# A change to a kernel

A Trainium2 kernel in Tile. Each change is traced through the code before it is run; then its result is given, and at the end why.

## The inputs

From the reference program:

~~~python
D_MODEL = 1024
BATCH = 1
SEQ = 2048
DEPTH = 2
HEAD_DIM = 64
N_HEADS = D_MODEL // HEAD_DIM
MEM_LEN = 256
MEM_HEADS = 4
SB_HEADS = (N_HEADS - MEM_HEADS) // 2
DIFF_HEADS = (N_HEADS - MEM_HEADS) // 2
DIFF_QK_DIM = HEAD_DIM // 2
DIFF_V_DIM = 2 * DIFF_QK_DIM
SWA_Q_HEADS = N_HEADS - MEM_HEADS
SWA_KV_HEADS = SWA_Q_HEADS // 4
SWA_GROUP = SWA_Q_HEADS // SWA_KV_HEADS
WINDOW = 128
BLOCK = 128
ROPE_THETA = 500000.0
ROPE_FRACTION = 4
MIX_WIDTH = N_HEADS * HEAD_DIM
DEEPNORM_ALPHA = (2 * DEPTH) ** 0.25
DEEPNORM_BETA = (8 * DEPTH) ** -0.25
LN_EPS = 1e-5
NEG_BIG = -1e30
N_EVEN = (DEPTH + 1) // 2
N_ODD = DEPTH // 2
EVEN_WIDTHS = (SB_HEADS * HEAD_DIM, SB_HEADS * HEAD_DIM, SB_HEADS * HEAD_DIM,
               DIFF_HEADS * 2 * DIFF_QK_DIM, DIFF_HEADS * 2 * DIFF_QK_DIM, DIFF_HEADS * DIFF_V_DIM,
               MEM_HEADS * HEAD_DIM, MIX_WIDTH)
EVEN_VALUE_SLOTS = (2, 5)
ODD_VALUE_SLOTS = (2,)
EVEN_IN = sum(EVEN_WIDTHS)
ODD_IN = sum(ODD_WIDTHS)
def setup_inputs(seed: int = 0) -> dict:
    key = jax.random.key(seed)
    ks = jax.random.split(key, 16)
    def nrm(k, shape, std):
        return std * jax.random.normal(k, shape, jnp.float32)
    fan = D_MODEL ** -0.5
    x = nrm(ks[0], (BATCH, SEQ, D_MODEL), 1.0)
    mem = nrm(ks[1], (BATCH, MEM_LEN, D_MODEL), 1.0)
    offsets = jax.random.randint(ks[2], (BATCH, 1), 0, 4096, dtype=jnp.int32)
    positions = offsets + jnp.arange(SEQ, dtype=jnp.int32)[None, :]
    memkv_scale = jnp.concatenate([jnp.ones((MEM_HEADS * HEAD_DIM,), jnp.float32),
                                   jnp.full((MEM_HEADS * HEAD_DIM,), DEEPNORM_BETA, jnp.float32)])
    out_std = MIX_WIDTH ** -0.5 * DEEPNORM_BETA
    return {
        'x': x,
        'mem': mem,
        'positions': positions,
        'w_in_even': nrm(ks[3], (N_EVEN, D_MODEL, EVEN_IN), fan) * _col_scale(EVEN_WIDTHS, EVEN_VALUE_SLOTS),
        'w_memkv_even': nrm(ks[4], (N_EVEN, D_MODEL, 2 * MEM_HEADS * HEAD_DIM), fan) * memkv_scale,
        'diff_lambda_even': nrm(ks[5], (N_EVEN, 4, DIFF_QK_DIM), 0.1),
        'diff_subln_even': 1.0 + nrm(ks[6], (N_EVEN, DIFF_V_DIM), 0.02),
        'w_out_even': nrm(ks[7], (N_EVEN, MIX_WIDTH, D_MODEL), out_std),
        'ln_g_even': 1.0 + nrm(ks[8], (N_EVEN, D_MODEL), 0.02),
        'ln_b_even': nrm(ks[9], (N_EVEN, D_MODEL), 0.02),
        'w_in_odd': nrm(ks[10], (N_ODD, D_MODEL, ODD_IN), fan) * _col_scale(ODD_WIDTHS, ODD_VALUE_SLOTS),
        'w_memkv_odd': nrm(ks[11], (N_ODD, D_MODEL, 2 * MEM_HEADS * HEAD_DIM), fan) * memkv_scale,
        'sinks_odd': nrm(ks[12], (N_ODD, SWA_Q_HEADS), 0.5),
        'w_out_odd': nrm(ks[13], (N_ODD, MIX_WIDTH, D_MODEL), out_std),
        'ln_g_odd': 1.0 + nrm(ks[14], (N_ODD, D_MODEL), 0.02),
        'ln_b_odd': nrm(ks[15], (N_ODD, D_MODEL), 0.02),
    }
def setup_inputs(seed=0):
    import zlib
    import numpy as np
    out = dict(_drawn_inputs(seed))
    spreads = {}
    factors = {'mem': 7.758,
     'w_memkv_even': 8.0,
     'diff_lambda_even': 8.0,
     'diff_subln_even': 8.0,
     'ln_g_even': 3.0,
     'ln_b_even': 2.848,
     'w_memkv_odd': 8.0,
     'sinks_odd': 64.0,
     'w_out_odd': 3.693,
     'ln_g_odd': 8.247,
     'ln_b_odd': 8.228}
    for name, (base, spread) in spreads.items():
        noise = np.random.default_rng([zlib.crc32(name.encode()), seed]).standard_normal(out[name].shape)
        drawn = base * np.exp(spread * noise) if base else spread * noise
        out[name] = jnp.asarray(drawn.astype(out[name].dtype))
    for name, factor in factors.items():
        out[name] = (out[name] * factor).astype(out[name].dtype)
    return out
~~~

## The kernel

This version passes the check below. Parts that the changes do not touch are left out, as marked.

~~~python
import math
from contextlib import ExitStack, contextmanager
import concourse.bass as bass
import concourse.tile as tile
from concourse import mybir
F32 = mybir.dt.float32
F32R = mybir.dt.float32r
BF16 = mybir.dt.bfloat16
I32 = mybir.dt.int32
AF = mybir.ActivationFunctionType
ALU = mybir.AluOpType
AX = mybir.AxisListType
S = 2048
D = 1024
P = 128
NB = S // P
TC = 512
NT = S // TC
NEG = -1e30
ALPHA = 4.0 ** 0.25
# ... lines 21 to 42 left out
class PinnedCore:
    def __init__(self, nc, tc, engines=("tensor", "vector", "scalar", "gpsimd")):
        for e in ("sync", "tensor", "vector", "scalar", "gpsimd"):
            setattr(self, e, Pinned(getattr(nc, e), tc) if e in engines else getattr(nc, e))
class Net:
    def __init__(self, ctx, tc, ins, out):
# ... lines 49 to 52 left out
        self.sb = ctx.enter_context(tc.tile_pool(name="sb", bufs=1))
        self.dr = ctx.enter_context(tc.tile_pool(name="dr", bufs=1, space=bass.MemoryType.DRAM))
        self.n = 0
        self.turns = {}
    def nm(self, base):
        self.n += 1
        return f"{base}_{self.n}"
    @contextmanager
    def phase(self, bufs, banks):
        old = getattr(self, "state", None)
        with ExitStack() as ctx:
# ... lines 64 to 71 stand in the diff
        width = {"big": 2048, "wo": 1024, "row": 2176, "ks": 2048, "ex": 2048,  "w": 1024, "rx": 1024, "gb": 1024, "kv": 2048, "cs": 1024, "vg": 1024}.get(tag, 512)
        n, pool = self.state[0][tag]
        return pool.tile([P, width] if shape is None else shape, dt, tag=tag, bufs=n, name=self.nm(tag))
    def psum(self, tag, shape=None):
        n, pool = self.state[1][tag]
        return pool.tile([P, 512] if shape is None else shape, F32, tag=tag, bufs=n, name=self.nm("ps" + tag))
    def tiny(self, w=8, dt=F32, tag="tiny", bufs=12):
        return self.sb.tile([P, w], dt, tag=tag, bufs=bufs, name=self.nm(tag))
    def dma(self, out, in_):
        out, in_ = (x.bitcast(F32) if x.dtype == F32R else x for x in (out, in_))
        self.nc.sync.dma_start(out, in_)
    def turn(self, key, pattern):
        k = self.turns.get(key, 0)
        self.turns[key] = k + 1
        return pattern[k % len(pattern)]
    def evac(self, out, in_, pattern="AV"):
        if self.turn(pattern, pattern) == "A":
            self.nc.scalar.copy(out, in_)
        else:
            self.nc.vector.tensor_copy(out, in_)
    def consts(self):
        nc, sb = self.nc, self.sb
        self.ident = sb.tile([P, P], F32, name="ident")
        self.dma(self.ident, self.i["consts"][0])
        self.identb = sb.tile([P, P], BF16, name="identb")
        nc.vector.tensor_copy(self.identb, self.ident)
        self.m_strict = sb.tile([P, P], BF16, name="m_strict")
        self.m_band = sb.tile([P, 2 * P], BF16, name="m_band")
        for k, dst in ((1, self.m_strict), (2, self.m_band[:, :P]), (3, self.m_band[:, P:])):
            t = self.t("c2")
# ... lines 102 to 111 left out
        nc.vector.tensor_copy(self.fold, self.ident[:, :64])
        nc.vector.tensor_add(self.fold, self.fold, self.ident[:, 64:])
        self.mhalf = sb.tile([P, 8], F32, name="mhalf")
        nc.vector.memset(self.mhalf, -0.5)
        dl = self.t("c2")
        self.dma(dl[:, :128], self.i["dl"].partition_broadcast(P))
        pr = self.t("c2")[:, :64]
# ... lines 119 to 122 left out
        ex = self.tiny(2)
        nc.scalar.activation(ex, sm, AF.Exp)
        self.nlam = sb.tile([P, 1], F32, name="nlam")
        nc.vector.tensor_sub(self.nlam, ex[:, 1:2], ex[:, 0:1])
# ... lines 127 to 132 left out
        self.sink = sb.tile([P, 12], F32, name="sink")
        self.dma(self.sink, self.i["sinks"].partition_broadcast(P))
    def rope_tables(self, k, sink):
        nc = self.nc
        for t in range(NT):
            posi = self.t("c2", I32)
# ... lines 139 to 151 left out
    def wtile(self, src):
        nc = self.nc
        raw = self.t("w")
        self.dma(raw, src)
        hi = self.t("w", F32R)
        lo = self.t("w", F32R)
# ... lines 158 to 160 left out
    def split(self, raw, tag):
        nc = self.nc
        hi, lo = self.t(tag, F32R), self.t(tag, F32R)
        nc.scalar.copy(hi, raw)
        nc.vector.tensor_sub(lo, raw, hi.bitcast(F32))
        return hi, lo
    def load_x(self, then):
        nc = self.nc
        self.xs = []
        for t in range(NT):
            row = []
            for h in range(2):
                hi, lo = self.t("big", F32R), self.t("big", F32R)
                n = 1024 if t or h else 512
                for c in range(0, 2048, n):
                    raw = self.t("w")[:, :n]
# ... lines 177 to 183 left out
    def xpart(self, t, c, k, sl=slice(0, 512)):
# ... lines 185 to 187 left out
        ps = self.psum("mm")
# ... lines 189 to 194 left out
    def spill_parts(self, ps, dst, t, scale=None):
        nc = self.nc
        hi = self.t("c2", F32R)
        lo = self.t("c2", F32R)
# ... lines 199 to 206 left out
    def rope(self, ps, cs, sn, shuf, t):
        nc = self.nc
        sl = slice(t * TC, (t + 1) * TC)
# ... lines 210 to 217 left out
    def layer1_proj(self):
        nc, dr = self.nc, self.dr
        W = self.i["we"]
# ... lines 221 to 230 left out
        self.om = dr.tile([2, P, S], F32, name="om")
        self.v1 = dr.tile([NB, P, 768], F32, name="v1")
        self.silu = [dr.tile([P, S], F32, name=f"silu{f}") for f in range(6)]
        self.m1 = dr.tile([8, P, S], F32, name="m1")
        self.mq = dr.tile([2, NT, P, 2, TC], F32R, name="mq")
# ... lines 236 to 241 left out
        next(kvs)
        rows = [18, 19, 1, 4, 2, 5]
        for t in range(NT):
            for w, dst in zip(ws, (self.sbq[0], self.sbk[0])):
                self.spill_parts(self.proj_t(w, t), dst, t)
            if t == 2:
                nxt = self.wtile(W[rows[0]])
            if t == 3:
                next(kvs)
        for k, dst in enumerate((0, 1, self.sbq[1], self.sbk[1], self.sbq[2], self.sbk[2])):
            w = nxt
            for t in range(NT):
                ps = self.proj_t(w, t)
                if k < 2:
                    q = self.t("c2")
                    nc.scalar.mul(q, ps, 0.125)
                    for hh in range(2):
                        qs = self.t("c2", F32R)
                        self.qstack_head(qs, q, hh)
                        self.dma(self.mq[dst, t, :, hh], qs)
                    next(tables)
                else:
                    self.spill_parts(ps, dst, t)
                    next(side)
                if t == 1:
                    nxt = self.wtile(W[rows[k + 1]]) if k < 5 else self.vtile(0)
                if t == 2 and k > 1 or t % 2 and k < 2 and k + t < 4:
                    next(kvs)
            if k == 1:
                side = self.memory(*self.mkv)
                kvs = self.memkv(self.i["wmo"], mem, False)
                next(kvs)
# ... lines 274 to 276 left out
        for _ in side:
            pass
        self.nc = plain
        self.ropes = [[self.t("w") for _ in range(2)] for _ in range(2)]
# ... lines 281 to 284 left out
        for p in range(3):
            for base, dst in ((9, self.dfq), (12, self.dfk)):
                w = nxt
                for t in range(NT):
                    if t == 2:
                        nxt = self.wtile(W[12 + p if base == 9 else 10 + p]) if base == 9 or p < 2 else None
                    r = self.rope(self.proj_t(w, t), *self.ropes[t // 2], SHUF_D, t % 2)
                    hi = self.t("c2", F32R)
                    lo = self.t("c2", F32R)
                    nc.scalar.copy(hi, r)
# ... lines 295 to 302 stand in the diff
            def store(t, ab, ang):
                nc.scalar.activation(ang, ang, AF.Sin)
                nc.scalar.activation(ab, ab, AF.Sin, bias=self.halfpi, scale=-1.0)
                self.dma(dst[0, :, t * TC:(t + 1) * TC], ab)
                self.dma(dst[1, :, t * TC:(t + 1) * TC], ang)
            return store
        yield from self.rope_tables(0, sink(self.rope1))
        yield from self.rope_tables(1, sink(self.rope2))
    def vtile(self, g):
        wv = []
        for c in range(0, 8, 4):
            raw, hi, lo = self.t("w", F32, [P, 4, 256]), self.t("w", F32R, [P, 4, 256]), self.t("w", F32R, [P, 4, 256])
            self.dma(raw, self.i["wv"][g, :, c:c + 4, :])
            self.nc.scalar.copy(hi, raw)
            self.nc.gpsimd.tensor_sub(lo, raw, hi.bitcast(F32))
            wv.append((hi, lo))
        return wv
    def values(self, g, ws, side):
        nc = self.nc
        wv = ws[0]
        for b in range(NB):
            ps = self.psum("mm")
            k = 0
            for c in range(8):
                for x_, w_ in ((0, 0), (0, 1), (1, 0)):
                    lhs = self.xpart(b // 4, c, x_, slice((b % 4) * P, (b % 4 + 1) * P))
                    nc.tensor.matmul(ps[:, :256], lhs, wv[c // 4][w_][:, c % 4, :], start=(k == 0), stop=(k == 23))
                    k += 1
            v = self.t("c2")
            self.evac(v[:, :256], ps[:, :256])
            self.dma(self.v1[b, :, 256 * g:256 * g + 256], v[:, :256])
            if b % 3 == 2:
                next(side, None)
            if b == 8:
                ws[0] = self.vtile(g + 1) if g < 2 else self.wtile(self.i["we"][9])
    def dup_parts(self, hi, lo, src, hh):
        nc = self.nc
        me, ot = slice(64 * hh, 64 * hh + 64), slice(64 - 64 * hh, 128 - 64 * hh)
        nc.scalar.copy(hi[me], src[me])
        nc.vector.tensor_sub(lo[me], src[me], hi[me].bitcast(F32))
        nc.scalar.copy(hi[ot], hi[me].bitcast(F32))
        nc.vector.tensor_copy(lo[ot], lo[me].bitcast(F32))
    def load_mem(self):
        mem = [self.t("w", F32, [P, 4, 256]) for _ in range(2)]
# ... lines 347 to 349 left out
    def memkv(self, W, mem, keep):
# ... lines 351 to 353 left out
        def load(f):
            w = self.t("w", F32, [P, 8, P])
            self.dma(w, W[f].rearrange("p (c f) -> p c f", c=8))
            return w
        nxt = load(0)
        for f in range(4):
            yield
            w, nxt = nxt, load(f + 1) if f < 3 else None
            if f < 2:
                ps = self.psum("mm")
# ... lines 364 to 366 left out
                for hh in range(2):
                    h_ = m[:, hh] if keep else self.t("c2", F32R, [P, 2, 256])
# ... lines 369 to 382 left out
    def tblocks(self, blocks, pattern="AV"):
        ps = self.psum("tp")
# ... lines 385 to 390 left out
    def softmax_pair(self, z, e, n0, sink=False):
# ... lines 392 to 420 left out
    def load_qstack(self, src, t):
        qs = self.t("qs", F32R, [P, 2, 2, 512])
# ... lines 423 to 428 left out
    def stick_breaking(self):
        nc = self.nc
        for p in range(3):
            if p == 0:
                qs = self.load_qstack(self.sbq[p], NT - 1)
# ... lines 434 to 441 left out
            for t in range(NT - 1, -1, -1):
                if p or t < NT - 1:
                    qs = self.load_qstack(self.sbq[p], t)
                sl = self.load_silu(self.silu[p], t)
                pv = self.psum("pv")
                for qi in range(3, -1, -1):
# ... lines 448 to 453 left out
                    for c in range(qb // 4, -1, -1):
# ... lines 455 to 457 left out
                        for hh in range(2):
# ... lines 459 to 466 left out
                            nc.scalar.activation(w[:, :m], z[:, :m], AF.Sigmoid, scale=0.125)
                            nc.scalar.activation(z[:, :m], z[:, :m], AF.Sigmoid, scale=-0.125)
# ... lines 469 to 473 left out
                            eng = nc.gpsimd if self.turn("mul", "PPPPV") == "P" else nc.vector
                            eng.tensor_mul(w[:, :m], w[:, :m], prr[:, lo:hi])
                            ws.append(w)
                        wT = [self.tblocks([w[:, j * P:(j + 1) * P] for j in range(m // P)]) for w in ws]
                        for j in range(m // P):
                            blk = c * 4 + j
                            for hh in range(2):
                                nc.tensor.matmul(pv[64 * hh:64 * hh + 64, qcol], vp[:, blk, 64 * hh:64 * hh + 64],
                                                 wT[hh][:, j * P:(j + 1) * P],
                                                 start=(hi == n and j == 0), stop=(c == 0 and j == m // P - 1))
                mt = self.t("c2")
                nc.vector.tensor_mul(mt, pv, sl)
                self.dma(self.m1[p, :, t * TC:(t + 1) * TC], mt)
    def differential(self):
        nc = self.nc
        self.nc = PinnedCore(nc, self.tc)
# ... lines 490 to 492 left out
        exps, pend, tail = [], [], []
        for c in range(NT - 1, -1, -1):
            self.load_dk(0, c)
        for c in range(NT):
# ... lines 497 to 500 left out
        def mixed(a, b):
            order = sorted([((i + 0.5) / len(a), 0, i) for i in range(len(a))] + [((i + 0.5) / len(b), 1, i) for i in range(len(b))])
            return [(a, b)[k][i] for _, k, i in order]
        def take(steps, k):
            for f in steps[:k]:
                f()
            del steps[:k]
        self.load_dq(0, 0, 0)
        for s in range(-2, len(units) + 1):
            scores, new = self.diff_scores(units[s + 2], rows) if s + 2 < len(units) else ([[]] * 4, [])
            mix = self.diff_mix(units[s + 1], rows) if 0 <= s + 1 < len(units) else [[]] * 4
            turns = self.diff_values(units[s], rows, tail) if 0 <= s < len(units) else []
            rest = tail[:]
            tail.clear()
            for b in range(4):
# ... lines 516 to 524 left out
                del exps[:2]
                beats += HEAD if s < 0 else 1
                n = max(0, int(total * beats / (4 * (len(units) + 2 * HEAD) * FILL)) - total + len(fill))
                work = mixed(work, fill[:n])
                del fill[:n]
                steps = mixed(scores[b], mix[b])
                if len(scores[b]) == 5 and mix[b]:
                    steps = scores[b][:2] + mix[b][:1] + scores[b][2:3] + mix[b][1:2] + scores[b][3:4] + mix[b][2:] + scores[b][4:]
                for f in mixed(steps, work):
                    f()
# ... lines 535 to 543 stand in the diff
            self.dma(k_[32 * g:32 * g + 32], self.dfk[p][g // 2, :, c * 512:c * 512 + 512].rearrange("(h r) t -> r h t", h=4))
        self.dk[p, c] = k_
    def load_dv(self, p, c):
        v = self.t("vc", F32, [P, 4, P])
        self.dma(v, self.v1[4 * c:4 * c + 4, :, 384 + p * P:384 + (p + 1) * P].rearrange("b k f -> k b f"))
        self.dv[p, c] = v
    def load_dq(self, p, k, h):
        for w in range(2):
            qs = self.t("qs", F32R, [P, 4, 256])
            lo = (k if w else 3 - k) * TC + 256 * (h if w else 1 - h)
            for g in range(4):
                self.dma(qs[32 * g:32 * g + 32], self.dfq[p][g % 2, :, lo:lo + 256].rearrange("(h r) t -> r h t", h=4))
            self.dq[p, k, h, w] = qs
    def diff_parts(self, unit):
        p, k, j = unit
        hi = 4 * (3 - k) + 3 - j
        return ((hi, 3 - k, 3 - j, (hi + 1) * P, 0), (4 * k + j, k, j, (4 * k + j + 1) * P, (hi + 1) * P))
    def diff_scores(self, unit, rows):
        p, k, j = unit
        scale = 32 ** -0.5
        parts = self.diff_parts(unit)
        def begin():
            if j == 0:
                self.dsum[p, k] = self.tiny(16, tag="s0", bufs=2)
# ... lines 568 to 573 left out
        def chunk(hc, w, c):
# ... lines 575 to 577 left out
            if c == 0 and w == 0:
                if hc == 0:
                    begin()
                rows[unit][0].append((self.t("row"), self.tiny(8, tag="mn", bufs=8)))
# ... lines 582 to 592 left out
            nc.vector.tensor_scalar(e[:, col + lo:col + hi], z[:, :m], -scale, before, ALU.mult, ALU.min,
                                    accum_out=mn[:, c:c + 1])
            if w and c == 0:
                first, k_ = rows[unit][0][hc][1], (parts[0][3] + 511) // 512
                nc.vector.tensor_reduce(first[:, :1], first[:, :k_], AX.X, ALU.min)
# ... lines 598 to 600 left out
        def exps(hc, w):
# ... lines 602 to 606 left out
            self.nc.scalar.activation(e[:, col:col + n], e[:, col:col + n], AF.Exp, bias=mn[:, 4 * w + (w and n > 512):4 * w + (w and n > 512) + 1], scale=-1.0, accum_out=acc)
        order = [(w, c) for w in range(2) for c in range((parts[w][3] + 511) // 512)]
        return ([[lambda hc=hc, w=w, c=c: chunk(hc, w, c) for w, c in order] for hc in range(4)],
                [lambda hc=hc, w=w: exps(hc, w) for hc in range(4) for w in range(2)])
    def diff_mix(self, unit, rows):
# ... lines 612 to 622 left out
        def mix(hh):
# ... lines 624 to 627 left out
            sl = slice(n, 17 * P)
            self.nc.vector.scalar_tensor_tensor(x[:, sl], y[:, sl], cf[hh][:, 1:2], x[:, sl], ALU.mult, ALU.add)
# ... lines 630 to 632 left out
    def diff_values(self, unit, rows, tail):
        p, k, j = unit
        parts = self.diff_parts(unit)
        def turn(w, c, hh, wT):
            qb, t, qi, n, col = parts[w]
            if j == 0 and c == 0 and hh == 0:
                self.dsl[p, t] = self.load_silu(self.silu[3 + p], t)
            lo, hi = col + c * 512, col + min(n, c * 512 + 512)
            wT.append(self.tblocks([rows[unit][0][2 * hh][0][:, b:b + P] for b in range(lo, hi, P)], EVAC_C))
        def product(w, c, half, wT):
            qb, t, qi, n, col = parts[w]
            nch = (n + 511) // 512
            if j == 0 and c == 0 and half == 0:
                self.dpv[p, t] = self.psum("pv")
            pv = self.dpv[p, t]
            for i in range(2 * half, min(2 * half + 2, qb + 1 - 4 * c)):
                for hh in range(2):
                    self.nc.tensor.matmul(pv[64 * hh:64 * hh + 64, qi * P:(qi + 1) * P], self.dv[p, c][:, i, 64 * hh:64 * hh + 64],
                                          wT[hh][:, i * P:(i + 1) * P], start=(c == 0 and i == 0), stop=(4 * c + i == qb))
            if j == 3 and c == nch - 1 and half:
                self.diff_norm(p, t, self.dsum[p, k][:, 8 * w:8 * w + 8], pv, tail)
# ... lines 654 to 657 left out
        for w in (1, 0):
            for c in range((parts[w][3] + 511) // 512):
                wT = []
                out.append(([lambda w=w, c=c, hh=hh, wT=wT: turn(w, c, hh, wT) for hh in range(2)],
                            [lambda w=w, c=c, half=half, wT=wT: product(w, c, half, wT) for half in range(2)]))
        return out
    def diff_norm(self, p, t, s0, pv, tail):
        uT = self.t("c2")
        self.nc.scalar.copy(uT, pv)
        x = {}
        def turn():
# ... lines 669 to 675 stand in the diff
            x["sq"] = self.t("c2")
            self.nc.scalar.activation(x["sq"], x["u"], AF.Square)
        def sums():
            v, t0 = self.tiny(8), self.tiny(8)
            self.nc.vector.reduce_sum(v, x["sq"].rearrange("p (h d) -> p h d", d=64), axis=AX.X)
            self.nc.vector.scalar_tensor_tensor(t0, s0, EPS, s0, ALU.mult, ALU.mult)
            self.nc.vector.scalar_tensor_tensor(v, v, 1.0 / 64, t0, ALU.mult, ALU.add)
            x["v"] = v
        def power():
            self.nc.gpsimd.tensor_tensor(x["v"], x["v"], self.mhalf, ALU.pow)
            u = x["u"].rearrange("p (h d) -> p h d", d=64)
            self.nc.gpsimd.tensor_mul(u, u, x["v"].unsqueeze(2).to_broadcast([P, 8, 64]))
        def back():
# ... lines 689 to 701 stand in the diff
        wo, raws, parts, res = {}, {}, {}, {}
        blocks = [(h, tb) for h in range(2) for tb in range(NB - 1, -1, -1)]
        def wload(h, k):
            raws[k] = self.t("rx", F32, [P, 512])
            self.dma(raws[k], i["woute"][tiles[k], :, 512 * h:512 * h + 512])
        def wsplit(k):
            w = self.t("wo", F32R, [P, 2, 512])
            self.nc.scalar.copy(w[:, 0, :], raws[k])
            self.nc.gpsimd.tensor_sub(w[:, 1, :], raws[k], w[:, 0, :].bitcast(F32))
            wo[k] = w
        def load(f):
            if f < len(blocks):
                h, tb = blocks[f]
                m = self.t("mp", F32, [P, 5, P])
                for k, (a, b) in ((0, (0, 3)), (3, (6, 8))):
                    self.dma(m[:, k:k + b - a], self.m1[a:b, :, tb * P:(tb + 1) * P].rearrange("f p t -> p f t"))
                parts[f] = m
        def resid(f):
            h, tb = blocks[f]
            res[f] = self.t("rx", F32, [P, 512])
            self.dma(res[f], i["x"][tb, :, 512 * h:512 * h + 512])
        def split(f):
            if f < len(blocks):
                m = parts[f]
                mh, ml = self.t("mp", F32R, [P, 5, P]), self.t("mp", F32R, [P, 5, P])
                self.nc.scalar.copy(mh, m)
                self.nc.gpsimd.tensor_sub(ml, m, mh.bitcast(F32))
                parts[f] = mh, ml
        def products(f, c):
            if c == 0:
                res["ps"] = self.psum("mm")
            for k, (a, b) in enumerate(((0, 0), (0, 1), (1, 0))):
                self.nc.tensor.matmul(res["ps"], parts[f][a][:, c, :], wo[c][:, b, :], start=(c == 0 and k == 0), stop=(c == 4 and k == 2))
        def finish(f):
            h, tb = blocks[f]
            self.nc.vector.scalar_tensor_tensor(res[f], res[f], ALPHA, res["ps"], ALU.mult, ALU.add)
            self.dma(self.rp[tb, :, 512 * h:512 * h + 512], res[f])
        for f in range(len(blocks)):
            h, tb = blocks[f]
            if tb == NB - 1:
                steps = [lambda h=h: wload(h, 0), lambda h=h: wload(h, 1)]
                for k in range(5):
                    steps.append(lambda k=k: wsplit(k))
                    if k < 3:
                        steps.append(lambda h=h, k=k: wload(h, k + 2))
                if f == 0:
                    steps = [lambda: load(0)] + steps + [lambda: split(0), lambda: load(1)]
                yield steps
            yield ([lambda f=f: resid(f), lambda f=f: split(f + 1)] + [lambda f=f, c=c: products(f, c) for c in range(5)]
                   + [lambda f=f: load(f + 2), lambda f=f: finish(f)])
    def memory(self, mk, mv):
        chunks = [(f, t) for f in range(2) for t in range(NT)]
# ... lines 754 to 758 left out
        e, wT, pv = {}, {}, {}
        cols = [slice(qi * P, (qi + 1) * P) for qi in range(4)]
        for u in range(34):
            if u > 1:
                k, qi = (u - 2) // 4, (u - 2) % 4
                f, t = chunks[k]
                if qi == 0:
                    pv[k] = self.psum("pv")
                self.mem_values(wT[u - 2], cols[qi], mv[:, :, f * P:(f + 1) * P], pv[k])
                if qi == 3:
                    o = self.t("c2")
                    self.evac(o, pv[k])
                    self.dma(self.om[f, :, t * TC:(t + 1) * TC], o)
            if 0 < u < 33:
                wT[u - 1] = self.mem_turn(e[u - 1])
# ... lines 774 to 778 left out
            yield
    def load_wo(self, wsrc, tiles, tag, cols=slice(0, 1024)):
        w = []
        n = cols.stop - cols.start
        for c in tiles:
            raw = self.t("rx", F32, [P, n])
            self.dma(raw, wsrc[c, :, cols])
            wt = self.t(tag, F32R, [P, 2, n])
            self.nc.scalar.copy(wt[:, 0, :], raw)
            self.nc.gpsimd.tensor_sub(wt[:, 1, :], raw, wt[:, 0, :].bitcast(F32))
            w.append(wt)
        return w
    def m_block(self, msrc, spans, tb):
        n = sum(b - a for a, b in spans)
        m, mh, ml = self.t("mp", F32, [P, n, P]), self.t("mp", F32R, [P, n, P]), self.t("mp", F32R, [P, n, P])
        k = 0
        for a, b in spans:
            self.dma(m[:, k:k + b - a], msrc[a:b, :, tb * P:(tb + 1) * P].rearrange("f p t -> p f t"))
            k += b - a
        self.nc.scalar.copy(mh, m)
        self.nc.gpsimd.tensor_sub(ml, m, mh.bitcast(F32))
        return mh, ml
    def out_mm(self, mp, w, hs):
        ps = self.psum("mm")
        n = len(w)
        k = 0
        for c in range(n):
            for a, b in ((0, 0), (0, 1), (1, 0)):
                self.nc.tensor.matmul(ps, mp[a][:, c, :], w[c][:, b, hs], start=(k == 0), stop=(k == 3 * n - 1))
                k += 1
        return ps
    def out_part(self, w, msrc, spans, xres, dst, tb, cols):
        nc = self.nc
        mp = self.m_block(msrc, spans, tb)
        n = cols.stop - cols.start
        r = self.t("rx", F32, [P, n])
# ... lines 815 to 826 stand in the diff
            st = self.tiny(12, tag="st", bufs=2)
            for h in range(2):
                hs = slice(h * 512, h * 512 + 512)
                ps = self.out_mm(mp, w, hs)
                if alpha is None:
                    nc.vector.tensor_add(r[:, hs], r[:, hs], ps)
                else:
                    nc.vector.scalar_tensor_tensor(r[:, hs], r[:, hs], alpha, ps, ALU.mult, ALU.add)
                nc.vector.bn_stats(st[:, 6 * h:6 * h + 6], r[:, hs])
            mvr = self.tiny(2)
            nc.vector.bn_aggr(mvr, st.rearrange("p (a s) -> p a s", a=2))
            rs = self.tiny(1)
            nc.gpsimd.tensor_scalar_add(rs, mvr[:, 1:2], EPS)
            nc.gpsimd.tensor_tensor(rs, rs, self.mhalf[:, :1], ALU.pow)
            nb = self.tiny(1)
            nc.vector.scalar_tensor_tensor(nb, mvr[:, 0:1], -1.0, rs, ALU.mult, ALU.mult)
# ... lines 843 to 865 stand in the diff
        self.nc.gpsimd.tensor_sub(qs[ot], src[me], qs[me].bitcast(F32))
    def qstack_from(self, src):
        qs = self.t("qs", F32R, [P, 2, 512])
        for hh in range(2):
            self.qstack_head(qs[:, hh, :], src, hh)
        return qs
    def rope2_chunk(self, ps, t, scale, n=P):
        nc = self.nc
        sl = slice(t * TC, (t + 1) * TC)
        cs = self.t("cs", F32, [P, 2, 512])
        self.dma(cs[:n], self.rope2[:, :n, sl].rearrange("k p t -> p k t"))
        q = self.t("c2")
        nc.scalar.mul(q[:n], ps[:n], scale)
        sw = self.t("c2")
        nc.vector.stream_shuffle(sw[:n], q[:n], SHUF_S)
        nc.gpsimd.tensor_mul(q[:n], q[:n], cs[:n, 0, :])
        nc.gpsimd.tensor_mul(sw[:n], sw[:n], cs[:n, 1, :])
        nc.gpsimd.tensor_add(q[:n], q[:n], sw[:n])
        return q
    def load_silu(self, src, t):
        sl = self.t("sl")
        self.dma(sl, src[:, t * TC:(t + 1) * TC])
        return sl
    def swa_scores(self, qb, head, qs, qcol, ks):
# ... lines 890 to 893 left out
        lo = n0 + qb % 4 * P
        for hh in range(2):
            nc.tensor.matmul(z[:, hh, n0:], self.identb, self.m_band[:, n0:], start=True, stop=False)
            for k in range(2):
                nc.tensor.matmul(z[:, hh, n0:], qs[:, hh, qcol], ks[:, k, lo:lo + 256 - n0], start=False, stop=(k == 1))
        nc.vector.tensor_copy(z[:, :, ns], self.sink[:, head:head + 2])
# ... lines 900 to 904 left out
    def swa_values(self, qb, wT, qcol, vg, pv):
        nb = 2 - (qb == 0)
        for i in range(nb):
            blk = qb - nb + 1 + i
            for hh in range(2):
                j = hh * nb + i
                self.nc.tensor.matmul(pv[64 * hh:64 * hh + 64, qcol], vg[blk // 4][:, blk % 4, :], wT[:, j * P:(j + 1) * P],
                                      start=(i == 0), stop=(i == nb - 1))
    def gates(self, W, dst, om=None, m1=None, order=None):
        nc = self.nc
        ws = {}
        for f, t in order or [(f, t) for f in range(8) for t in range(NT)]:
            if f not in ws:
                ws[f] = self.wtile(W[f])
            sl = slice(t * TC, (t + 1) * TC)
            ps = self.proj_t(ws[f], t)
            sg = self.t("c2")
            nc.scalar.activation(sg, ps, AF.Sigmoid)
            nc.vector.tensor_mul(sg, ps, sg)
            if om is not None and f >= 6:
                o = self.t("c2")
                self.dma(o, om[f - 6, :, sl])
                nc.vector.tensor_mul(sg, sg, o)
# ... lines 928 to 933 stand in the diff
        self.v2 = [dr.tile([NT, P, 256], F32, name=f"v2_{g}") for g in range(3)]
        for g in range(3):
            w = self.wtile(self.i["wo"][g])
            for t in t_order:
                sl = slice(t * TC, (t + 1) * TC)
                ps = self.proj_t(w, t)
                vt = self.t("c2")
                nc.vector.tensor_copy(vt[:64], ps[64:])
                r = self.rope2_chunk(ps, t, 1.0, 64)
                hi, lo = self.t("c2", F32R), self.t("c2", F32R)
                nc.scalar.copy(hi[:64], r[:64])
                nc.vector.tensor_sub(lo[:64], r[:64], hi[:64].bitcast(F32))
                self.dma(self.k2[g][:, 0, sl], hi[:64])
                self.dma(self.k2[g][:, 1, sl], lo[:64])
                tp = self.psum("tp")
                for j in range(4):
                    nc.tensor.transpose(tp[:, j * 64:(j + 1) * 64], vt[:64, j * P:(j + 1) * P], self.ident[:64, :64])
                v = self.t("c2")
                nc.vector.tensor_copy(v[:, :256], tp[:, :256])
                self.dma(self.v2[g][t], v[:, :256])
    def layer2(self):
        nc = self.nc
# ... lines 956 to 962 stand in the diff
            return wts[f]
        def queries(i):
            f, t = order[i]
            got = {}
            def part(n):
                if n == 0:
                    got["ps"] = self.psum("mm")
# ... lines 970 to 972 left out
                        self.nc.tensor.matmul(got["ps"], w[a][:, c, :], self.xpart(t, c, b), start=(c == 0 and k == 0),
                                              stop=(c == 7 and k == 2))
                if n == 3:
                    if f < 6:
                        q = self.rope2_chunk(got["ps"], t, 0.125)
                    else:
                        q = self.t("c2")
# ... lines 980 to 984 left out
        def load_k(i):
            f, t = order[i]
            if f < 6:
                ks[f, t] = self.t("kc", F32R, [P, 2, 640])
# ... lines 989 to 991 left out
            elif i % 4 == 0:
                ks[f] = self.t("kc", F32R, [P, 2, 2, 256])
                self.dma(ks[f], self.mk2[f - 6])
        def load_v(i):
            f, t = order[i]
            if f < 6:
                vs[f, t] = self.t("vg", F32, [P, 4, 64])
                self.dma(vs[f, t], self.v2[f // 2][t].rearrange("p (j d) -> p j d", j=4))
            elif i % 4 == 0:
                vs[f] = self.t("vg", F32, [P, 2, P])
                self.dma(vs[f], self.mv2[:, :, (f - 6) * P:(f - 5) * P])
            sls[i] = self.load_silu(self.silu2[f], t)
        cols = [slice(qi * P, (qi + 1) * P) for qi in range(4)]
# ... lines 1005 to 1009 left out
        for u in range(128 + 4):
            while fill and fill[0][0] <= u:
                fill.pop(0)[1]()
            if u % 4 == 0 and u < 124:
                load_k(u // 4 + 1)
            if u > 3:
                i, qi = (u - 4) // 4, (u - 4) % 4
                f, t = order[i]
                if qi == 0:
                    pvs[i] = self.psum("pv")
                if f < 6:
                    v = {t_: vs.get((f, t_)) for t_ in (t - 1, t)}
                    self.swa_values(4 * t + qi, wTs.pop(u - 4), cols[qi], v, pvs[i])
# ... lines 1023 to 1029 stand in the diff
                f, t = order[(u - 3) // 4]
                wTs[u - 3] = self.swa_turn(4 * t + (u - 3) % 4, es.pop(u - 3)) if f < 6 else self.mem_turn(es.pop(u - 3))
            if u < 128:
                i, qi = u // 4, u % 4
                f, t = order[i]
                if f < 6:
                    es[u] = self.swa_scores(4 * t + qi, 2 * f, qss[i], cols[qi], ks[f, t])
                else:
                    es[u] = self.mem_scores(qss[i], cols[qi], ks[f])
            if u % 4 == 3 and u < 124:
                load_v(u // 4 + 1)
        self.nc = nc
    def run(self):
        nc, dr, i = self.nc, self.dr, self.i
        with self.phase({"big": 16, "w": 13, "c2": 9, "mv": 2}, {"mm": 3, "z": 2, "tp": 2, "pv": 1}):
            self.layer1_proj()
# ... lines 1046 to 1075 stand in the diff
        net.run()
    return net
def layout(inputs):
    import numpy as np
    a = {k: np.asarray(v) for k, v in inputs.items()}
    def tiles(w):
# ... lines 1082 to 1084 left out
    we, wo = a["w_in_even"][0], a["w_in_odd"][0]
    cq, ck, cv, cm, cg = (wo[:, s:e] for s, e in ((0, 768), (768, 960), (960, 1152), (1152, 1408), (1408, 2432)))
# ... lines 1087 to 1095 left out
    return {
        "x": np.ascontiguousarray(x.reshape(NB, P, D)),
        "xT": np.ascontiguousarray(x.reshape(NT, TC, 2, 4, P).transpose(0, 2, 4, 3, 1).reshape(NT, 2, P, 2048)),
# ... lines 1099 to 1104 left out
        "wo": tiles(np.concatenate([kv, cq, cm, cg], 1)),
# ... lines 1106 to 1110 left out
        "woute": np.ascontiguousarray(a["w_out_even"][0].reshape(8, P, D)),
        "wouto": np.ascontiguousarray(a["w_out_odd"][0].reshape(8, P, D)),
        "ln_ge": np.ascontiguousarray(a["ln_g_even"][0]),
        "ln_be": np.ascontiguousarray(a["ln_b_even"][0]),
        "ln_go": np.ascontiguousarray(a["ln_g_odd"][0]),
        "ln_bo": np.ascontiguousarray(a["ln_b_odd"][0]),
    }
def kernel(**inputs):
# ... lines 1119 to 1122 left out
    for name, arr in layout(inputs).items():
        arrays[f"in_{name}_dram"] = arr
        args[name] = nc.dram_tensor(f"in_{name}_dram", arr.shape, mybir.dt.from_np(arr.dtype), kind="ExternalInput").ap()
    out = nc.dram_tensor("out_0_dram", (NB, P, D), F32, kind="ExternalOutput").ap()
# ... lines 1127 to 1130 left out
~~~

## The check

Each version is built for the chip and then run in the instruction-level simulator with its race detector on. The run must end, and the outputs must be finite and agree with the reference within bounds. A version can fail by a data race, a semaphore race, a deadlock, NaN or inf, wrong values, a read of memory that it has not written, or a refusal by the build. The simulator fills memory that was never written with NaN and refuses most reads of bytes that still belong to an earlier tile. Tile gives a tile its slot at its first write; tiles of one tag take their slots in the order in which the code first writes them, while other ready work may be reordered; a deadlock over slots is found when the kernel is built.

## Change 1, to the kernel above

~~~diff
--- before.py
+++ after.py
@@ -64,8 +64,11 @@
             pools = {}
             for k, n in bufs.items():
                 pools[k] = n, ctx.enter_context(self.tc.tile_pool(name=self.nm("p" + k), bufs=1, reuse_waits="tile"))
-            ps = ctx.enter_context(self.tc.tile_pool(name=self.nm("pp"), bufs=1, space=bass.MemoryType.PSUM, reuse_waits="tile"))
-            self.state = ({**(old[0] if old else {}), **pools}, {k: (n, ps) for k, n in banks.items()})
+            if banks:
+                ps = ctx.enter_context(self.tc.tile_pool(name=self.nm("pp"), bufs=1, space=bass.MemoryType.PSUM, reuse_waits="tile"))
+                banks = {k: (n, ps) for k, n in banks.items()}
+            old = old or ({}, {})
+            self.state = ({**old[0], **pools}, {**old[1], **banks})
             yield
         self.state = old
     def t(self, tag, dt=F32, shape=None):
@@ -295,8 +298,9 @@
                     nc.gpsimd.tensor_sub(lo, r, hi.bitcast(F32))
                     self.dma(dst[p][0, :, t * TC:(t + 1) * TC], hi)
                     self.dma(dst[p][1, :, t * TC:(t + 1) * TC], lo)
-        self.gates(W[20:28], self.silu, self.om, self.m1,
-                   [(f, t) for f in range(6) for t in range(NT)] + [(f, t) for t in range(NT) for f in (6, 7)])
+        for _ in self.gates(W[20:28], self.silu, self.om, self.m1,
+                            [(f, t) for f in range(6) for t in range(NT)] + [(f, t) for t in range(NT) for f in (6, 7)]):
+            pass
     def rope_all(self):
         nc = self.nc
         def sink(dst):
@@ -535,9 +539,9 @@
                 exps += new[2 * b:2 * b + 2]
                 take(rest, -(-len(rest) // (4 - b)))
         take(pend, 9)
-        take(tail, 99)
         take(fill, len(fill))
         self.nc = nc
+        return tail
     def load_dk(self, p, c):
         k_ = self.t("kc", F32R, [P, 4, 512])
         for g in range(4):
@@ -669,7 +673,6 @@
             x["tp"] = self.psum("tp")
             for j in range(4):
                 self.nc.tensor.transpose(x["tp"][:, j * P:(j + 1) * P], uT[:, j * P:(j + 1) * P], self.ident)
-        def copy():
             x["u"] = self.t("c2")
             self.nc.scalar.copy(x["u"], x["tp"])
         def square():
@@ -689,13 +692,12 @@
             x["tb"] = self.psum("tp")
             for j in range(4):
                 self.nc.tensor.transpose(x["tb"][:, j * P:(j + 1) * P], x["u"][:, j * P:(j + 1) * P], self.ident)
-        def scale():
             mt = self.t("c2")
             self.nc.vector.scalar_tensor_tensor(mt, x["tb"], self.subg, self.dsl[p, t], ALU.mult, ALU.mult)
             self.dma(self.m1[3 + p, :, t * TC:(t + 1) * TC], mt)
         def nothing():
             pass
-        tail.extend([turn, copy, square, sums, power, nothing, nothing, back, scale])
+        tail.extend([turn, nothing, square, sums, power, nothing, nothing, back])
     def filler(self):
         i = self.i
         tiles = (0, 1, 2, 6, 7)
@@ -815,12 +817,12 @@
         self.dma(r, xres[tb, :, cols])
         nc.vector.scalar_tensor_tensor(r, r, ALPHA, self.out_mm(mp, w, slice(0, n)), ALU.mult, ALU.add)
         self.dma(dst[tb, :, cols], r)
-    def out_proj(self, w, msrc, spans, res, alpha, lng, lnb, sink):
+    def out_proj(self, w, msrc, spans, res, alpha, lng, lnb, tbs):
         nc = self.nc
         g, b = self.t("gb"), self.t("gb")
         self.dma(g, lng.partition_broadcast(P))
         self.dma(b, lnb.partition_broadcast(P))
-        for tb in range(NB - 1, -1, -1):
+        for tb in tbs:
             mp = self.m_block(msrc, spans, tb)
             r = self.t("rx")
             self.dma(r, res[tb])
@@ -843,23 +845,56 @@
             nc.scalar.activation(r, r, AF.Identity, bias=nb, scale=rs)
             nc.gpsimd.tensor_mul(r, r, g)
             nc.vector.tensor_add(r, r, b)
-            sink(tb, r)
-    def x2_sink(self):
-        nc = self.nc
+            yield tb, r
+    def join(self, tail):
+        nc, i = self.nc, self.i
+        self.nc = PinnedCore(nc, self.tc, ("tensor",))
         self.x2 = self.dr.tile([NB, P, D], F32, name="x2")
-        self.xraw = {}
-        def sink(tb, r):
+        order = (3, 0, 2, 1)
+        last = order[-1]
+        tbs = [4 * t + q for t in order for q in range(3, -1, -1)]
+        xs, raws = {}, {}
+        w = self.load_wo(i["woute"], (3, 4, 5), "big")
+        raws[0] = self.t("big")
+        blocks = self.out_proj(w, self.m1, ((3, 6),), self.rp, None, i["ln_ge"], i["ln_be"], tbs)
+        def turn(tb, r):
             self.dma(self.x2[tb], r)
             t, q = tb // 4, tb % 4
+            sl = slice(q * P, (q + 1) * P)
             for h in range(2):
-                if (t, h) not in self.xraw:
-                    self.xraw[t, h] = self.t("ex" if (t, h) == (0, 1) else "big")
-                raw = self.xraw[t, h].rearrange("p (c t) -> p c t", c=4)
                 ps = self.psum("tp")
                 for j in range(4):
-                    nc.tensor.transpose(ps[:, j * P:(j + 1) * P], r[:, (4 * h + j) * P:(4 * h + j + 1) * P], self.ident)
-                nc.scalar.copy(raw[:, :, q * P:(q + 1) * P], ps.rearrange("p (c t) -> p c t", c=4))
-        return sink
+                    self.nc.tensor.transpose(ps[:, j * P:(j + 1) * P], r[:, (4 * h + j) * P:(4 * h + j + 1) * P], self.ident)
+                view = [ps.rearrange("p (c t) -> p c t", c=4)]
+                if t == last:
+                    if h not in raws:
+                        raws[h] = self.t("ex")
+                    nc.scalar.copy(raws[h].rearrange("p (c t) -> p c t", c=4)[:, :, sl], view[0])
+                else:
+                    if (t, h) not in xs:
+                        xs[t, h] = self.t("big", F32R), self.t("big", F32R)
+                    hi, lo = (x.rearrange("p (c t) -> p c t", c=4)[:, :, sl] for x in xs[t, h])
+                    nc.scalar.copy(hi, view[0])
+                    nc.vector.tensor_sub(lo, view[0], hi.bitcast(F32))
+        ready = []
+        for k in range(NB):
+            ready.append(next(blocks))
+            for f in tail[:3]:
+                f()
+            del tail[:3]
+            if len(ready) > 2:
+                turn(*ready.pop(0))
+        self.xs = [[xs.get((t, h)) for h in range(2)] for t in range(NT)]
+        gates = self.gates(i["wo"][11:19], self.silu2, order=[(f, t) for t in order for f in range(2)])
+        for k in range(6):
+            next(gates)
+            if ready:
+                turn(*ready.pop(0))
+                if not ready:
+                    self.xs[last] = [self.split(raws[h], "big") for h in range(2)]
+        for _ in gates:
+            pass
+        self.nc = nc
     def qstack_head(self, qs, src, hh):
         me, ot = slice(64 * hh, 64 * hh + 64), slice(64 - 64 * hh, 128 - 64 * hh)
         self.nc.scalar.copy(qs[me], src[me])
@@ -928,6 +963,7 @@
                 self.dma(m1[f, :, sl], sg)
             else:
                 self.dma(dst[f][:, sl], sg)
+            yield
     def layer2_kv(self, t_order):
         nc, dr = self.nc, self.dr
         self.k2 = [dr.tile([64, 2, S], F32R, name=f"k2_{g}") for g in range(3)]
@@ -956,7 +992,7 @@
         self.nc = PinnedCore(nc, self.tc, ("tensor",))
         W = self.i["wo"]
         wts, qss, sls, es, wTs, pvs, ks, vs = {}, {}, {}, {}, {}, {}, {}, {}
-        order = [(f, t) for f in range(7) for t in range(NT)] + [(7, t) for t in range(NT - 1, -1, -1)]
+        order = [(f, t) for f in range(7) for t in range(NT)] + [(7, t) for t in (3, 0, 2, 1)]
         def weights(f):
             if f not in wts:
                 wts[f] = self.wtile(W[3 + f])
@@ -1023,7 +1059,7 @@
                 else:
                     self.mem_values(wTs.pop(u - 4), cols[qi], vs[f], pvs[i])
                 if qi == 3:
-                    mt = self.t("c2")
+                    mt = self.t("mt")
                     nc.vector.tensor_mul(mt, pvs.pop(i), sls.pop(i))
                     self.dma(self.m2[f, :, t * TC:(t + 1) * TC], mt)
             if 2 < u < 131:
@@ -1046,30 +1082,28 @@
         with self.phase({"kv": 6, "qs": 2, "row": 5, "wb": 6, "wT": 6, "sl": 2, "c2": 2}, {"z": 4, "tp": 3, "pv": 1}):
             self.stick_breaking()
         self.rp = dr.tile([NB, P, D], F32, name="rp")
-        with self.phase({"wo": 5, "mp": 5, "rx": 2, "row": 9, "c2": 3, "sl": 2, "wT": 4, "vc": 4, "qs": 4, "kc": 6},
-                        {"mm": 1, "z": 3, "tp": 2, "pv": 2}):
-            self.differential()
         self.silu2 = [dr.tile([P, S], F32, name=f"silu2_{f}") for f in range(8)]
         self.m2 = dr.tile([8, P, S], F32, name="m2")
-        with self.phase({"big": 16}, {}):
-            with self.phase({"ex": 1}, {}):
-                with self.phase({"mp": 6, "rx": 6, "gb": 2}, {"mm": 4, "tp": 4}):
-                    w = self.load_wo(i["woute"], (3, 4, 5), "big")
-                    self.out_proj(w, self.m1, ((3, 6),), self.rp, None, i["ln_ge"], i["ln_be"], self.x2_sink())
-                with self.phase({"w": 6, "c2": 8, "cs": 2}, {"mm": 6, "tp": 2}):
-                    xs = {t: [self.split(self.xraw[t, h], "big") for h in range(2)] for t in range(NT - 1, -1, -1)}
-                    self.xs = [xs[t] for t in range(NT)]
-                    first = [(f, t) for t in range(NT - 1, -1, -1) for f in range(2)]
-                    self.gates(i["wo"][11:19], self.silu2, order=first)
-                    self.layer2_kv(range(NT))
-                    self.gates(i["wo"][11:19], self.silu2, order=[(f, t) for f in range(2, 8) for t in range(NT)])
-            with self.phase({"sl": 2, "vg": 4, "wT": 3, "e": 4, "kc": 2, "c2": 4, "qs": 2, "cs": 2, "w": 5},
-                            {"mm": 2, "z": 2, "tp": 2, "pv": 2}):
-                self.layer2()
-        with self.phase({"rx": 6, "mp": 8, "big": 8, "gb": 2}, {"mm": 8}):
-            w = self.load_wo(i["wouto"], range(8), "big")
-            self.out_proj(w, self.m2, ((0, 8),), self.x2, ALPHA, i["ln_go"], i["ln_bo"],
-                          lambda tb, r: self.dma(self.out[tb], r))
+        with self.phase({"c2": 3, "sl": 2}, {}):
+            with self.phase({"wo": 5, "mp": 5, "rx": 2, "row": 9, "wT": 4, "vc": 4, "qs": 4, "kc": 6},
+                            {"mm": 1, "z": 3, "tp": 2, "pv": 2}):
+                tail = self.differential()
+            with self.phase({"big": 16}, {}):
+                with self.phase({"w": 5}, {"mm": 5, "tp": 3}):
+                    with self.phase({"ex": 1, "mp": 6, "rx": 5, "gb": 2}, {}):
+                        self.join(tail)
+                    with self.phase({"w": 5, "c2": 8, "cs": 2}, {}):
+                        self.layer2_kv(range(NT))
+                        for _ in self.gates(i["wo"][11:19], self.silu2, order=[(f, t) for f in range(2, 8) for t in range(NT)]):
+                            pass
+                with self.phase({"vg": 4, "wT": 3, "e": 4, "kc": 2, "mt": 1, "qs": 2, "cs": 2, "w": 5},
+                                {"mm": 2, "z": 2, "tp": 2, "pv": 2}):
+                    self.layer2()
+            with self.phase({"mp": 8, "rx": 6, "big": 8, "gb": 2}, {"mm": 8}):
+                w = self.load_wo(i["wouto"], range(8), "big")
+                tbs = [4 * t + q for t in (3, 0, 2, 1) for q in range(3, -1, -1)]
+                for tb, r in self.out_proj(w, self.m2, ((0, 8),), self.x2, ALPHA, i["ln_go"], i["ln_bo"], tbs):
+                    self.dma(self.out[tb], r)
 def build(tc, ins, out):
     with ExitStack() as ctx:
         net = Net(ctx, tc, ins, out)
~~~

### Trace

1. Hunks in order.
- `phase`: opens a PSUM pool only if `banks` is non-empty, and inherits the outer bank map.
- Layer 1: `gates` is drained by a for loop.
- `differential`: no longer runs the leftover `tail`; returns it.
- `diff_norm`: nine steps become eight. `turn` also does the copy to `u`, and `back` also does the scaling and the m1 store.
- `out_proj`: takes `tbs` and yields `tb, r`.
- `x2_sink` becomes `join`, touching tags big, ex, rx, mp, gb, w, c2 and banks mm 5, tp 3.
- `gates`: a yield per item.
- `layer2`: f=7 takes t in (3,0,2,1), and `mt` gets its own tag.
- `run`: phases renested, with c2 3 and sl 2 outermost.

2. `phase` state. On the first phase `old` is None, becomes `({}, {})`, and is restored as that pair. A two-item tuple is truthy, so the next `old or ({}, {})` keeps it. In the phase `{"c2": 3, "sl": 2}, {}` no PSUM pool is opened. The banks live inside are 1+3+2+2=8, then 5+3=8, then 2+2+2+2=8, then 8. The inner phases with `{}` inherit mm and tp from the enclosing one. No moment has two PSUM pools open.

3. Generators. `gates` is called in three forms, each consumed by a loop or `next`. `out_proj` is called twice. `blocks` yields 16 times and has nothing after its last yield, so leaving it suspended loses no instruction.

4. Which steps are in the returned `tail`? In the last trip, `tail.clear()` empties it after `rest = tail[:]`, and `take(rest, -(-len(rest) // (4 - b)))` takes all at b=3. `take(pend, 9)` can run the last products, whose `diff_norm` adds eight steps (sixteen if both norms were delayed). The lines filling `pend` are left out, so both counts are carried on.

5. Do these closures touch closed pools? `uT` was written from `pv` inside `diff_norm`, while the old PSUM pool was open, and lies in c2, now outermost. `self.dsl[p, t]` lies in sl, outermost. `s0` is in `sb`. `x["tp"]` and `x["tb"]` are taken by `self.psum("tp")` when run, so from the pool of join. Every tile they read is still open.

6. Does `out_proj` read m1 rows 3 to 5 before the tail writes them? `diff_parts` pairs t=3-k (w=0) with t=k (w=1). `load_dq(0, 0, 0)` puts k=0 first; the units list itself is left out. With k=1 last, the delayed norms have t=2 and perhaps t=1. The join trips read t=3 at k=0..3, t=0 at k=4..7, t=2 at k=8..11 and t=1 at k=12..15. `for f in tail[:3]` finishes eight steps in trip 2, or sixteen in trip 5. Both come before trip 8, so the DRAM read follows the write in program order and Tile tracks it. The odd order (3,0,2,1) is what makes this hold.

7. c2 with three slots in the tail: `uT`, `u`, then `sq`; `uT` ends at its transposes, `sq` at `reduce_sum`, and `mt` takes a free slot. With a second norm, `uT_b` is the extra one: uT_b, u_a, sq_a, then mt_a after sq_a ends. Three suffice. The gate `sg` comes after the tail and needs one.

8. big, sixteen slots, in order of first write. Three for `w`. For t=3,0,2: hi and lo for two h, 12 tiles, fifteen in all. `raws[0]` is first written in the first t=1 turn: sixteenth. `raws[1]` is in ex. The splits need four more: `w` ended at block 15's `out_mm`, giving three; h=0 takes two, h=1's hi the third. h=1's lo needs `raws[0]`, whose last reader is h=0's `tensor_sub(lo, raw, ...)`, earlier in the code. `raws[0]` is requested early, but its slot comes at the first write, so nothing is blocked. A free-pool choice meets every need; no cycle.

9. Lag of turns: trip k=2 has three entries and turns block 0; after k=15, blocks 14 and 15 remain, both t=1 (q=1,0). rx has five: three live r's at most. mp 6 is two blocks of three. Gate items run (0,3),(1,3),(0,0),(1,0),(0,2),(1,2) in the six `next` calls. The trip k=1 turns block 15 and assigns `self.xs[last]`. The first t=1 gate is the seventh. `xs.get` returning None for t=1 is therefore never read.

10. w with five slots in join: raw0, hi0, lo0, raw1, hi1 fill five; lo1 takes raw0's slot. hi and lo of both filters stay live: 4, fine. In `layer2_kv` a fresh w pool of five shadows the outer one, with one filter at a time.

11. Space, join (KiB): c2 6, sl 4, big 128, w 20, ex 8, mp 6×1.5=9, rx 20, gb 8 = 203. The differential phase: 6+4+20+12.5+4+76.5+8+8+16+48 = 203, unchanged from the passing version if wT is fp32. In bytes join is 207872; the differential, with wT at 2048 each, is also 207872. If wT is bf16 the latter is 4 KiB less, and the margin to roughly 208 KiB minus `sb` then matters. `tblocks` feeds the wT tiles as moving operand next to an F32 `self.dv` in the same matmul, which speaks for four-byte elements. The kv phase: 10+128+20+20+16+8 = 202. layer2: sl 4 + c2 6 + mt 2 equals the old 4+8.

12. New operands. `nc.vector.tensor_sub(lo, view[0], hi.bitcast(F32))` has one PSUM input and one SBUF input; the Trainium skill's PSUM page allows VectorE one tensor input from PSUM. The scalar copy reads PSUM and writes SBUF. Both readers of the bank are on different engines, but the subtraction reads `hi`, so it waits for the copy: no bank collision. hi and lo values equal those of `split` after a copy.

13. Pinned tensor queue: each transposed r and each `u` is produced by earlier code, so no operand of these transposes stands against the pinned program order. Lazy `nc = self.nc` in the generators picks the pinned core, set before the first `next`. `gb` holds g and b for all blocks.

14. layer2: `mt` falls to width 512, one slot, freed by its DMA. c2 3 holds q and sw of `rope2_chunk`. sl keeps two, with `load_v` at the end of the trip that pops the older. The left-out fill lines use `order`; f=7 keeps `i % 4 == 0` loads valid, and m2 stores cover all four t before the final `out_proj`.

15. Weighing: no fault found. The riskiest access is the m1 read in `m_block` while the tail is pending, closed by `del tail[:3]` finishing before trip 8. The remaining risk is space in join and the unseen units order. The forecast is a pass.

Verdict before the run: it passes the check (chance of passing: 84 in 100).

### Result

The version passed the check.

## Why change 1 passed

A near version deadlocked:

~~~text
DeadlockException: Deadlock detected!
Tile w_3767_17936 (needed by I-17938, InstTensorTensor from kernel.py::162) is waiting for a slot of tag 'w' of pool 'pw_3534' (bufs=4); all of that tag's slots are held by w_3759_17887, w_3760_17888, w_3765_17933, w_3766_17935.
If the tiles on a line above must be live at the same time, raise bufs= for their tag or give some of them another tag.
  line 1161, in kernel: with tile.TileContext(nc, schedule_with_timeline_sim=True) as tc:
~~~

From that version to this one:

~~~diff
--- before.py
+++ after.py
@@ -1090,5 +1090,5 @@
                 tail = self.differential()
             with self.phase({"big": 16}, {}):
-                with self.phase({"w": 4, "c2": 2}, {"mm": 5, "tp": 3}):
+                with self.phase({"w": 5}, {"mm": 5, "tp": 3}):
                     with self.phase({"ex": 1, "mp": 6, "rx": 5, "gb": 2}, {}):
                         self.join(tail)
~~~

The place that the near version points to is tag `w` in `join`. Its gate order, `[(f, t) for t in order for f in range(2)]`, alternates two filters, so filter 0's hi and lo must stay live while `wtile` builds filter 1. At filter 1's `lo`, the live tiles are hi0, lo0, raw1, hi1 and lo1: five. raw0's slot is free by then, since its split has run. `with self.phase({"w": 5}, {"mm": 5, "tp": 3}):` supplies exactly five.

The near version had `{"w": 4, "c2": 2}`. Its message names `w_3767_17936` waiting for an InstTensorTensor, with `w_3759_17887`, `w_3760_17888`, `w_3765_17933` and `w_3766_17935` holding all four slots. By the numbering these are likely hi0 and lo0, then raw1 and hi1. raw1 and hi1 are read by the very subtraction that needs the new tile, and hi0 and lo0 wait for later gates of filter 0, which stand in the pinned tensor queue behind filter 1's first gate, and that gate needs lo1, so no slot can be freed.

The fifth slot costs 4 KiB, and dropping the inner `c2` pair returns 4 KiB. `join` then uses the outer `c2` of three, and its total stays 203 KiB. The slot rule comes from the check's description and the message; the liveness comes from the code.

On a chip. No chip run of this version is shown, and a pass in the simulator leaves that open.

The trace in hindsight. The forecast was right. Step 10 decides it: "4, fine" for the kept hi and lo, with the count "raw0, hi0, lo0, raw1, hi1 fill five; lo1 takes raw0's slot". The near run confirms that four slots are too few. One remark goes too far: step 6 says that the order (3,0,2,1) "is what makes this hold". If the tail has eight steps, it ends in trip 2, and the old order 3, 2, 1, 0 would read t=2 only from trip 4. On step 6's own assumption of k=1 last, the new order matters only for a tail of sixteen steps, which ends in trip 5. Recounted: 203 KiB or 207872 bytes for `join` and for the differential phase (with four-byte wT), 202 KiB for the kv phase, tail done in trip 2 or trip 5, sixteen `big` slots. Step 6 guessed the order of `units` and step 4 the filling of `pend`, both left out; step 11 guessed the dtype of wT. The pass settles the space doubt and the tail order in the simulator.

To carry over. When a gate loop is reordered to alternate filters, count the tag's tiles at the last first-write of the next filter's split: kept hi and lo, plus raw, hi and lo of the new one, against the pool's `bufs`.
